# A change to a kernel

A Trainium2 kernel in raw Bass. Each change is traced through the code before it is run; then its result is given, and at the end why.

## The inputs

From the reference program:

~~~python
D_MODEL = 1024
BATCH = 1
SEQ = 512
DEPTH = 2
DEC_BATCH = 8
DEC_SEQ = 8
PAST_LEN = 4096
PAGE_SIZE = 128
HEAD_DIM = 64
H_A = 8
H_B = 8
H_C = D_MODEL // HEAD_DIM
D_A = H_A * HEAD_DIM
D_B = H_B * HEAD_DIM
D_C = H_C * HEAD_DIM
LORA_W = 64
LORA_A = 64
LORA_G = 128
RW_SPLITS = (D_A, 2 * D_A, 3 * D_A, 3 * D_A + LORA_W, 3 * D_A + LORA_W + LORA_A)
RW_COLS = 3 * D_A + LORA_W + LORA_A + LORA_G
FOX_COLS = 3 * D_B + H_B
EVEN_COLS = RW_COLS + FOX_COLS
ODD_COLS = 3 * D_C
D_FF = 4 * D_MODEL
DIL_PAIRS = ((128, 1), (512, 4), (2048, 16))
MAX_WINDOW = max(w for w, _ in DIL_PAIRS)
Q_BLOCK = 128
ROPE_THETA = 10000.0
NORM_EPS = 1e-6
LNX_EPS = 64e-5
ATTN_SCALE = HEAD_DIM ** -0.5
N_EVEN = (DEPTH + 1) // 2
N_ODD = DEPTH // 2
f32 = jnp.float32
kernel_name = "rwkv7_fox_dilated_hybrid_step"
~~~

The reference program's inputs, by name, type and shape:

~~~text
x_prompt: float32 [1, 512, 1024]
x_sample: float32 [8, 8, 1024]
cache_fox_k: float32 [1, 320, 128, 8, 64]
cache_fox_v: float32 [1, 320, 128, 8, 64]
cache_fox_logf: float32 [1, 320, 128, 8]
state_rwkv_wkv: float32 [1, 8, 8, 64, 64]
state_rwkv_shift: float32 [1, 8, 1792]
state_dil_k: float32 [1, 8, 2048, 16, 64]
state_dil_v: float32 [1, 8, 2048, 16, 64]
page_table: int32 [8, 32]
c_prompt: float32 [1, 1024]
c_sample: float32 [8, 1024]
ada_w: float32 [2, 2, 1024, 3072]
ada_b: float32 [2, 2, 3072]
norm_pre: float32 [2, 2, 1024]
norm_post: float32 [2, 2, 1024]
mlp_up: float32 [2, 1024, 4096]
mlp_down: float32 [2, 4096, 1024]
ev_w_in: float32 [1, 1024, 3336]
ev_w_out: float32 [1, 1024, 1024]
rw_mu: float32 [1, 1792]
rw_w0: float32 [1, 512]
rw_w2: float32 [1, 64, 512]
rw_a0: float32 [1, 512]
rw_a2: float32 [1, 64, 512]
rw_g2: float32 [1, 128, 512]
rw_k_k: float32 [1, 512]
rw_k_a: float32 [1, 512]
rw_r_k: float32 [1, 8, 64]
rw_lnx_w: float32 [1, 512]
rw_lnx_b: float32 [1, 512]
fox_b_f: float32 [1, 8]
od_w_in: float32 [1, 1024, 3072]
od_w_out: float32 [1, 1024, 1024]
~~~

## The kernel

This version passes the check below. Parts that the changes do not touch are left out, as marked.

~~~python
from contextlib import ExitStack
import numpy as np
import concourse.bass as bass
from concourse import mybir
P = 128
D = 1024
KC = D // P
NPR = 512
NSEQ, NNEW = 8, 8
NDEC = NSEQ * NNEW
TOK = NPR + NDEC
HALF = TOK // 2
NTILE = NPR // P
HD = 64
DA = 512
RWC, FXC, ODC = 14, 12, 24
RW_COLS = RWC * P
PAGES, PAGE = 32, 128
FF = 4096
# ... lines 20 to 23 left out
NW = 4
BODY = 8
WSCALE = 64.0
OUT_SCALE = (1 / WSCALE, 4 / WSCALE, 1 / WSCALE, 4 / WSCALE)
INV_SQRT_E = float(np.exp(np.float64(-0.5)))
F32 = mybir.dt.float32
F16 = mybir.dt.float16
# ... lines 31 to 35 left out
ds = bass.ds
def shape_constants():
# ... lines 38 to 77 left out
    odd = {}
# ... lines 79 to 87 left out
    odd["cos"] = np.tile(np.cos(ang.astype(np.float64)), (4, 1))
    odd["sin"] = np.tile(np.sin(ang.astype(np.float64)), (4, 1))
# ... lines 90 to 104 left out
    def pack(d):
        at, n = {}, 0
# ... lines 107 to 121 left out
    def __init__(self, eng, sem, start=0):
        self.eng, self.sem, self.base, self.n = eng, sem, start, 0
# ... lines 124 to 131 left out
def build_trunk(nc, I, O):
# ... lines 133 to 135 left out
    def sem(name):
        count[0] += 1
        live.append(nc.alloc_semaphore(name=f"{name}_{count[0]}"))
        return live[-1]
# ... lines 140 to 143 left out
    def clear_spent():
        if spent:
            nc.clear_and_free_semaphores(list(spent))
            spent.clear()
    def recycling(f):
        def g(*a, **k):
            mark = len(live)
            f(*a, **k)
            recycle(mark)
        return g
    def sb(scope, name, shape, dt=F32):
        count[0] += 1
        return scope.enter_context(nc.sbuf_tensor(f"{name}_{count[0]}", shape, dt))
    bank = [top.enter_context(nc.psum_tensor(f"bank{i}", [P, 512], F32)) for i in range(8)]
    flat = lambda t: t[:, :, :].rearrange("p a b -> p (a b)")
    (at_c, _), (at_rw, _), (at_od, _), _ = shape_constants()
    width = lambda at: sum(n for _, n in at.values())
    xT = sb(top, "xT", [P, KC, TOK])
    hT = sb(top, "hT", [P, KC, TOK])
    yT = sb(top, "yT", [P, KC, TOK])
    wring = [sb(top, f"wring{i}", [P, KC, P]) for i in range(NW)]
    cst = sb(top, "cst", [P, width(at_c)])
    C = {k: cst[:, o:o + n] for k, (o, n) in at_c.items()}
    mod = sb(top, "mod", [P, 96, 9])
# ... lines 168 to 170 left out
    std = sb(top, "std", [P, TOK])
    rstd = sb(top, "rstd", [P, TOK])
# ... lines 173 to 182 left out
    eps_rms, one_col, eps_lnx, tiny = (C["small"][:, j:j + 1] for j in range(4))
    passed = sem("passed")
    def wait_apart(eng, s, value):
        eng.wait_ge(s, value)
        eng.sem_inc(passed, 1)
    w_loaded = [sem(f"w_loaded{i}") for i in range(NW)]
    w_free = sem("w_free")
    def cols_of(w, first=0):
        v = w.rearrange("(k p) n -> p k n", p=P)
        return lambda kb, oc: v[:, kb * KC:(kb + 1) * KC, ds(first + oc * P, P)]
# ... lines 193 to 205 stand in the diff
            return seg_base[ODIN] + 2 * s - 3
        if k == ADA[3]:
            return seg_base[ODIN] + min(2 * s + 4, s + 24)
        return seg_base[k] + s
    def over_units(eng, lo, hi, one):
        loops = (hi - lo) // BODY
        if loops >= 2:
            with eng.Fori(0, loops) as i:
                for s in range(BODY):
                    one(i, lo + s)
# ... lines 216 to 218 left out
    def load_weights(eng, k, lo, hi):
        view, _, parts = segs[k]
        def one(i, s):
            u = place(k, s)
            wait_apart(eng, w_free, i * BODY + (u + 1))
            dst = wring[u % NW][:, :, :]
            if k in ADA:
                dst = dst.rearrange("p (a b) n -> p a (b n)", a=2)
            eng.dma_start(dst, view(s % parts, i * (BODY // parts) + s // parts)).then_inc(w_loaded[u % NW], 16)
        over_units(eng, lo, hi, one)
    def stream(eng, k):
        load_weights(eng, k, NW, segs[k][1])
        if k + 1 < len(segs):
            load_weights(eng, k + 1, 0, NW)
    def wait_weights(pe, k, i, s):
        u = place(k, s)
        pe.wait_ge(w_loaded[u % NW], i * (16 * BODY // NW) + 16 * (u // NW + 1))
        return wring[u % NW]
    def conditioning(subs, modrow):
        rows_ok, rows_out, mod_mm, mod_ok = (sem(n) for n in ("rows_ok", "rows_out", "mod_mm", "mod_ok"))
        def group(pe, sub, c):
            g = 6 * subs.index(sub) + c
            pe.wait_ge(rows_out, g + 1)
            for s in range(4 * c, 4 * c + 4):
                unit(pe, sub, s, bank[4 + g % 2])
        def unit(pe, sub, s, out):
            w = wait_weights(pe, ADA[sub], 0, s).rearrange("p (a b) n -> p a (b n)", a=2)
            for g in range(4):
                a, half = g % 2, g // 2
                last = nc.tensor.matmul(out[32 * g:32 * g + 32, 0:256], scT[:, 2 * (s % 4) + a, :], w[:, a, 256 * half:256 * half + 256],
                                        start=(s % 4 == 0), stop=(s % 4 == 3), tile_position=(0, 32 * g))
            last.then_inc(w_free, 1)
            if s % 4 == 3:
                pe.wait_ge(w_free, NW + place(ADA[sub], s) + 1)
                pe.sem_inc(rows_ok, 1)
        def copy_rows(eng, copy, sub, c):
# ... lines 255 to 259 left out
            copy(modrow[i % len(modrow)][:, 2 * P * c:2 * P * c + 2 * P], bank[4 + g % 2][:, 0:2 * P]).then_inc(rows_out, 1)
# ... lines 261 to 288 left out
    def load_and_turn(decay):
        with ExitStack() as sc:
# ... lines 291 to 301 left out
            t_ok, hi_ok, lo_ok, r_ok, r_out = (sem(n) for n in ("t_ok", "hi_ok", "lo_ok", "r_ok", "r_out"))
# ... lines 303 to 325 left out
                def _(sp):
                    sp.dma_start(crow[0:1, :], I["c_prompt"]).then_inc(c_in, 16)
                    sp.dma_start(crow[1:9, :], I["c_sample"]).then_inc(c_in, 16)
                    sp.dma_start(cst[:, :], I["cst_common"]).then_inc(cst_in, 16)
                    sp.dma_start(xrow[:, 0:4, :], I["x_prompt"][0].rearrange("(t p) n -> p t n", p=P)).then_inc(x_in, 16)
                    sp.dma_start(xrow[0:NDEC, 4, :], I["x_sample"].rearrange("b t n -> (b t) n")).then_inc(x_in, 16)
                    load_weights(sp, ADA[0], 0, NW)
                    sp.dma_start(pgc[:, :], I["cst_pages"]).then_inc(pg_in, 16)
                    stream(sp, ADA[0])
# ... lines 335 to 462 left out
                        cond["copy"](dve, nc.vector.tensor_copy, 0, c)
# ... lines 464 to 491 left out
                    nc.vector.scalar_tensor_tensor(pt_odd[:, :], pt_odd[:, :], C["place"][:, 0:1], pt_f[:, 0::2], ALU.mult, ALU.add).then_inc(pf_ok, 1)
                    dve.wait_ge(pf_ok, 3)
                    nc.vector.tensor_scalar(vrow_of[:, :], pt_odd[:, :], float(PAGE // 2), C["place"][:, 1:2], ALU.mult, ALU.add).then_inc(pf_ok, 1)
# ... lines 495 to 497 left out
    def dec(ap):
        return ap.rearrange("p (b t) -> p b t", b=NSEQ)
    def per_seq(j):
        return mod[:, j, 1:9].unsqueeze(2).to_broadcast([P, NSEQ, NNEW])
    def split_views(t):
        v = flat(t).bitcast(F16).rearrange("p (m k t) -> p m k t", m=2, t=TOK)
        return v[:, 0], v[:, 1]
    def ones_sums(pe, banks, src, start, stop):
        for h in range(2):
            last = nc.tensor.matmul(banks[h][:, 0:HALF], C["ones"], src[:, h * HALF:(h + 1) * HALF], start=start, stop=stop)
        return last
# ... lines 509 to 511 left out
    def inverse(dve, std_ok, done):
        for h in range(2):
            cols = slice(h * HALF, (h + 1) * HALF)
# ... lines 515 to 524 left out
    def renorm(sub, add, whole=False, root_known=False):
        high, rest = split_views(yT)
        std1, inv1, scaled, added, squared, sum2, std2, inv2 = (
            sem(n) for n in ("std1", "inv1", "scaled", "added", "squared", "sum2", "std2", "inv2"))
        smp, high_s, rest_s, u_ok, high_ok, rest_ok, whole_ok = (sem(n) for n in ("smp", "high_s", "rest_s", "u_ok", "high_ok", "rest_ok", "whole_ok"))
        B, A = 24 * sub, 24 * sub + 8
# ... lines 531 to 564 left out
        def on_dve(dve, splits):
# ... lines 566 to 586 left out
            nc.vector.tensor_tensor(rest[:, :, late], hT[:, :, late], high[:, :, late], ALU.subtract).then_inc(rest_s, 1)
# ... lines 588 to 598 left out
    def mixed_split():
        high, rest = split_views(hT)
        high_ok, rest_ok = sem("high_ok"), sem("rest_ok")
        def on_act(act, splits):
            splits()
            for k in range(KC):
                nc.scalar.copy(high[:, k, :], yT[:, k, :]).then_inc(high_ok, 1)
        def on_dve(dve, splits):
            splits()
            for k in range(KC):
                dve.wait_ge(high_ok, k + 1)
                nc.vector.tensor_tensor(rest[:, k, :], yT[:, k, :], high[:, k, :], ALU.subtract).then_inc(rest_ok, 1)
# ... lines 611 to 613 left out
    def project_gated(k, rhs, sub, before=None, sp_last=None):
        acc, sq = std, rstd
        G, scale = 24 * sub + 16, OUT_SCALE[sub]
        sq_a, sq_d, acc_ok = sem("sq_a"), sem("sq_d"), sem("acc_ok")
        def copy_act(act, oc, ps):
            act.wait_ge(acc_ok, oc + 1)
            nc.scalar.activation(sq[:, 0:HALF], ps[:, 0:HALF], ACT.Square, scale=scale).then_inc(sq_a, 1)
            return nc.scalar.mul(yT[:, oc, 0:HALF], ps[:, 0:HALF], mod[:, G + oc, 0:1])
        def copy_dve(dve, oc, ps):
            n = NPR - HALF
            dve.wait_ge(acc_ok, oc + 1)
            nc.vector.tensor_copy(sq[:, HALF:TOK], ps[:, 0:HALF]).then_inc(sq_d, 1)
            dve.wait_ge(sq_d, 2 * oc + 1)
            nc.vector.scalar_tensor_tensor(sq[:, HALF:TOK], sq[:, HALF:TOK], scale * scale, sq[:, HALF:TOK], ALU.mult, ALU.mult).then_inc(sq_d, 1)
            nc.vector.tensor_tensor(dec(yT[:, oc, NPR:TOK]), dec(ps[:, n:HALF]), per_seq(G + oc), ALU.mult).then_inc(smp_d, 1)
            return nc.vector.tensor_scalar(yT[:, oc, HALF:NPR], ps[:, 0:n], mod[:, G + oc, 0:1], None, ALU.mult)
        smp_d = sem("smp_d")
        def on_pool(pool):
            nc.gpsimd.memset(acc[:, :], 0.0).then_inc(acc_ok, 1)
            for oc in range(KC - 1):
                pool.wait_ge(acc_ok, oc + 1)
                pool.wait_ge(sq_a, oc + 1)
                pool.wait_ge(sq_d, 2 * oc + 2)
                nc.gpsimd.tensor_tensor(acc[:, :], acc[:, :], sq[:, :], ALU.add).then_inc(acc_ok, 1)
        def after_pe(pe):
            pe.wait_ge(acc_ok, KC)
            ones_sums(pe, bank[4:6], acc, True, False)
            pe.wait_ge(sq_a, KC)
            pe.wait_ge(sq_d, 2 * KC)
            ones_sums(pe, bank[4:6], sq, False, True)
        def after_dve(dve):
# ... lines 645 to 658 stand in the diff
            def with_next(eng, split, evacuate, first, extra, done):
                def one(i, s):
                    split(i, s + 1)
                    evacuate(i, s)
                    if s in extra:
                        extra[s](eng, done)
                def splits():
                    split(0, 0)
                    split(0, 1)
                if before:
                    first(eng, splits)
# ... lines 670 to 672 left out
                lo = 1 if before else 0
                if unrolled:
# ... lines 675 to 679 left out
            with nc.Block() as block:
                @block.sync
                def _(sp):
                    if on_sp:
                        on_sp(sp)
                    if load:
                        load(sp)
                    else:
                        stream(sp, k)
                    if sp_last:
                        sp_last(sp)
                @block.tensor
                def _(pe):
                    def room(i, s):
                        pe.wait_ge(w_free, i * BODY + (NW + place(k, s) + 1))
                        if s % parts == 0:
                            pe.wait_ge(act_out, out(i, s) + 1)
                            pe.wait_ge(dve_out, out(i, s) + 1)
                    def chunk(s, c):
                        b = 2 * (s // parts % 2)
                        for m, (w, x) in enumerate(((WH, high), (WH, rest), (WL, high))):
# ... lines 701 to 706 left out
                    def one(i, s):
                        room(i, s)
                        for c in range(KC):
                            if c == KC - 1 and s in pe_within:
                                if s + 1 < n:
                                    pe.wait_ge(w_free, NW + place(k, s + 1) + 1)
                                pe_within[s](pe)
                            last = chunk(s, c)
                        last.then_inc(unit_ok, 1)
# ... lines 716 to 718 left out
                    if before:
# ... lines 720 to 722 left out
                        for c in range(KC):
                            before["ready"](pe, c)
                            for s in range(2):
                                last = chunk(s, c)
                                if c == KC - 1:
                                    last.then_inc(unit_ok, 1)
# ... lines 729 to 736 left out
                def _(act):
                    act.sem_inc(unit_ok, 2)
                    act.sem_inc(act_out, 2)
                    def split(i, s):
                        w = wait_weights(act, k, i, s)
                        act.wait_ge(unit_ok, i * BODY + (s + 1))
                        nc.scalar.mul(WH[s % 2][:, :, :], w[:, :, :], WSCALE).then_inc(high_ok, 1)
                    def evacuate(i, s):
                        if s % parts < parts - 1:
                            return
                        act.wait_ge(unit_ok, i * BODY + (s + 3))
                        if single:
                            act.wait_ge(act_out, out(i, s) + 2)
                        copy_act(act, out(i, s), bank[2 * (s // parts % 2)]).then_inc(act_out, 1)
                    with_next(act, split, evacuate, before and before["act"], between.get("act", {}), act_out)
                    if after_act:
                        after_act(act)
                @block.vector
                def _(dve):
                    dve.sem_inc(dve_out, 2)
                    def split(i, s):
                        w = wring[place(k, s) % NW]
                        dve.wait_ge(high_ok, i * BODY + (s + 1))
                        nc.vector.scalar_tensor_tensor(WL[s % 2][:, :, :], w[:, :, :], WSCALE, WH[s % 2][:, :, :], ALU.mult, ALU.subtract).then_inc(w_free, 1)
                    def evacuate(i, s):
                        if s % parts < parts - 1:
                            return
                        dve.wait_ge(unit_ok, i * BODY + (s + 3))
                        if single:
                            dve.wait_ge(dve_out, out(i, s) + 2)
                        copy_dve(dve, out(i, s), bank[2 * (s // parts % 2) + 1]).then_inc(dve_out, 1)
                    with_next(dve, split, evacuate, before and before["dve"], between.get("dve", {}), dve_out)
                    if after_dve:
                        after_dve(dve)
                @block.gpsimd
                def _(pool):
                    clear_spent()
                    if on_pool:
                        on_pool(pool)
    def project_mixed(k, sub, sp_last=None):
        project_gated(k, split_views(hT), sub, before=mixed_split(), sp_last=sp_last)
    def scaled_copies(dst, scale=1 / WSCALE):
        return (lambda e, oc, ps: nc.scalar.mul(chunk_at(dst, oc, 0, HALF), ps[:, 0:HALF], scale),
                lambda e, oc, ps: nc.vector.tensor_scalar(chunk_at(dst, oc, HALF, TOK), ps[:, 0:HALF], scale, None, ALU.mult))
    def chunk_at(dst, oc, lo, hi):
        if isinstance(dst, tuple):
# ... lines 783 to 818 stand in the diff
        for src, c0, n, rows in jobs:
            for t in range(NTILE + 1):
                for q in range(0, n, 4):
                    groups.append((src, c0, q, t, rows))
        with nc.Block() as block:
            @block.tensor
            def _(pe):
                for g, (src, c0, q, t, rows) in enumerate(groups):
                    if g >= 4:
                        pe.wait_ge(d_out if g % 2 else a_out, (g - 4) // 2 + 1)
                    m = P if t < NTILE else NDEC
                    for j in range(4):
                        last = nc.tensor.transpose(bank[g % 4][0:m, j * P:(j + 1) * P], src[:, c0 + q + j, t * P:t * P + m], ident)
                    last.then_inc(turned, 1)
                if extra:
                    extra["pe"](pe)
            @block.scalar
            def _(act):
                for g, (src, c0, q, t, rows) in enumerate(groups):
                    if g % 2 == 0:
                        m = P if t < NTILE else NDEC
                        act.wait_ge(turned, g + 1)
                        nc.scalar.copy(rows(t)[0:m, q * P:(q + 4) * P], bank[g % 4][0:m, :]).then_inc(a_out, 1)
                if extra:
                    extra["act"](act)
            @block.vector
            def _(dve):
                for g, (src, c0, q, t, rows) in enumerate(groups):
                    if g % 2 == 1:
                        m = P if t < NTILE else NDEC
                        dve.wait_ge(turned, g + 1)
                        nc.vector.tensor_copy(rows(t)[0:m, q * P:(q + 4) * P], bank[g % 4][0:m, :]).then_inc(d_out, 1)
                if extra:
                    extra["dve"](dve, a_out)
            @block.sync
            def _(sp):
                if extra:
                    extra["sp"](sp, a_out, d_out)
    stored = sem("stored")
    n_stored = [0]
    def store(eng, dst, src):
        n_stored[0] += 1
        eng.dma_start(dst, src).then_inc(stored, 16)
# ... lines 862 to 866 left out
    def attend_prompt(npairs, qT, kT, vrows, chunk0, bias_of, scope, S, PT, late_mask=None, out_room=None, on_sp=None, on_pool=None):
# ... lines 868 to 949 left out
                def out(pr):
                    if out_room and pr == 0:
                        out_room(dve)
                    dve.wait_ge(o_ok, pr + 1)
                    nc.vector.tensor_copy(yT[:, chunk0 + pr, 0:NPR], mixed[:, :]).then_inc(scale_ok, 1)
                    dve.wait_ge(scale_ok, pr + 1)
                    nc.vector.tensor_tensor(yT[:, chunk0 + pr, 0:NPR], yT[:, chunk0 + pr, 0:NPR], total[:, :], ALU.mult).then_inc(oc_ok, 1)
# ... lines 957 to 991 left out
            def _(sp):
                on_sp(sp)
            @block.gpsimd
            def _(pool):
                for U in range(NU):
                    pr, qt = divmod(U, 4)
                    if on_pool and U == 2:
                        on_pool(pool)
                    pool.wait_ge(inv_ok, U + 1)
                    if qt == 0 and pr:
                        pool.wait_ge(sum_ok, pr)
                    for h in range(2):
                        nc.gpsimd.tensor_scalar(DG[h][:, qt, :], ident, rinv[:, U % SR, h:h + 1], None, ALU.mult).then_inc(dg_ok, 1)
    def attend_past(nt, E, TU, KR, VR, LEAD, chunk0, Q, KNEW, VNEW, load_k, load_v, bias_of, new_bias_of, K_home, k_in, V_home=(), v_first=(), LANDED=16, V_LANDED=16):
        QB, QH, QL = Q
# ... lines 1007 to 1024 left out
        with ExitStack() as sc:
# ... lines 1026 to 1057 left out
            def take_v(eng, t):
# ... lines 1059 to 1065 left out
                dst, landed, _ = v_home(t)
                load_v(eng, t, dst, landed)
            with nc.Block() as block:
                @block.sync
                def _(sp):
                    for t in range(KR, NT_):
                        sp.wait_ge(kt_ok, (t - KR + 1) * TU)
                        load_k(sp, t, K[t % KR], k_in[t % KR])
                    for x in range(VR, nt):
                        if x < VR + KR or x in late:
                            take_v(sp, LAST + x)
                @block.gpsimd
                def _(pool):
                    for t in range(NT_):
                        if t % nt == VR - 1:
                            s = t // nt
                            pool.wait_ge(cmx_ok, 2 * s + 2)
                            nc.gpsimd.partition_all_reduce(amx[:, s % 2, :], cmx[:, s % 2, :], P, RMAX).then_inc(amx_ok, 1)
                        x = t - LAST
                        if t >= len(V_home) and (x < VR or (x >= VR + KR and x not in late)):
                            take_v(pool, t)
                @block.tensor
                def _(pe):
                    def turn(n):
                        t, part = divmod(n, TU)
# ... lines 1091 to 1117 left out
                    def values(m):
# ... lines 1119 to 1127 left out
                        for u in range(u0, u0 + SG):
                            n = s * nu + u
                            t, part = divmod(n, TU)
# ... lines 1131 to 1166 left out
                def _(act):
                    def high(n):
                        i = n % NB
                        act.wait_ge(kt_ok, n + 1)
                        if n >= NB:
                            act.wait_ge(sc_ok, n - NB + 1)
                        nc.scalar.copy(KH[i][:, :], turned[n % NT][:, :]).then_inc(hi_out, 1)
# ... lines 1174 to 1185 left out
                def _(dve):
                    def low(n):
                        i = n % NB
                        dve.wait_ge(hi_out, n + 1)
                        nc.vector.tensor_tensor(KL[i][:, :], turned[n % NT][:, :], KH[i][:, :], ALU.subtract).then_inc(lo_out, 1)
                    def half(g):
# ... lines 1192 to 1260 left out
                    for vb in range(2 * E):
                        nb = 4 // E
                        for half_ in range(E):
                            for hp in range(2):
                                c, col = chunk0 + 4 * half_, NPR + vb * nb * 8
                                src = bank[vb][64 * hp:64 * hp + 64, :].rearrange("d (b e j r) -> d e j b r", b=nb, e=E, j=4)[:, half_, :, :, 8 * hp:8 * hp + 8]
                                dst = yT[64 * hp:64 * hp + 64, c:c + 4, col:col + nb * 8].rearrange("d j (b q) -> d j b q", b=nb)
                                nc.vector.tensor_copy(dst, src).then_inc(back_out, 1)
                    dve.wait_ge(back_out, 4 * E * E)
    def query_steps(Q, src, halves):
        dst, high, rest = Q
# ... lines 1272 to 1289 left out
    def fox(decay):
        with ExitStack() as outer:
            QB, QH, QL = [sb(outer, n, [P, NSEQ, 4, 16], dt) for n, dt in (("QB", F32), ("QH", F16), ("QL", F16))]
# ... lines 1293 to 1327 left out
            with ExitStack() as sc:
# ... lines 1329 to 1331 left out
                t1, t2 = hT[0:8, 0, :], hT[0:8, 1, :]
# ... lines 1333 to 1336 left out
                first = renorm(0, False, whole=True, root_known=True)
                steps = query_steps((QB, QH, QL), qkT, 1)
# ... lines 1339 to 1423 left out
                attend_prompt(4, qkT[:, 0:4, :], qkT[:, 4:8, :], vrows, 4, lambda h, n: NB[:, h, 0:n], sc,
                              [sb(sc, f"S{i}", [P, 2, NPR]) for i in range(3)], [sb(sc, f"PT{i}", [P, 2, 13, P]) for i in range(2)], C["causal"],
                              on_sp=first_reads, on_pool=first_values)
# ... lines 1427 to 1431 left out
    def rwkv():
        with ExitStack() as sc:
# ... lines 1434 to 1439 left out
            S = [sb(sc, f"S{i}", [P, 4, 64]) for i in range(2)]
# ... lines 1441 to 1517 left out
                def _(sp):
                    store(sp, O["shift_p"], lst[0:1, :])
                    store(sp, O["shift_s"], lst[1:9, :])
                    load_weights(sp, ADA[1], NW, 24)
                    load_weights(sp, ADA[2], 0, 24)
                    load_weights(sp, EVOUT, 0, NW)
# ... lines 1524 to 1671 left out
            with nc.Block() as block:
                @block.sync
                def _(sp):
                    sp.dma_start(s0v[:, :, :, :], I["state_rwkv_wkv"][0].rearrange("b h v k -> v b h k")).then_inc(s0_in, 16)
                @block.tensor
                def _(pe):
# ... lines 1678 to 1685 left out
                    def matrices(t):
                        for half in range(2):
# ... lines 1688 to 1692 left out
                            for pr in (2 * half, 2 * half + 1):
                                for j, v in enumerate((kdT, bdT)):
                                    for q, hp in ((0, 0), (1, 1), (0, 1), (1, 0)):
                                        if q in chunks(t):
                                            at = 256 * (pr % 2) + 128 * j
# ... lines 1698 to 1747 left out
                    def pairs(q):
# ... lines 1749 to 1979 left out
            with nc.Block() as block:
                @block.sync
                def _(sp):
                    sp.wait_ge(f_d, 4)
                    sp.wait_ge(f_a, 5)
                    store(sp, O["wkv_s"].rearrange("b h v k -> v b h k"), sout.rearrange("p b (h k) -> p b h k", h=8))
                    store(sp, O["wkv_p"].rearrange("h v k -> v h k"), pout.rearrange("p (h k) -> p h k", h=8))
                @block.tensor
                def _(pe):
# ... lines 1989 to 2008 left out
                    for j in range(4):
                        for b in (2 * j, 2 * j + 1):
                            for a in range(4):
                                at = (b % 2) * 256 + a * 64
# ... lines 2013 to 2067 left out
                def _(act):
# ... lines 2069 to 2074 left out
                    def affine(c):
                        act.wait_ge(scaled, c + 1)
                        nc.scalar.activation(y[:, c, 0:NPR], y[:, c, 0:NPR], ACT.Identity, bias=vec[:, V_LB + c:V_LB + c + 1],
                                             scale=vec[:, V_LW + c:V_LW + c + 1]).then_inc(shifted, 1)
# ... lines 2079 to 2100 left out
                    nc.scalar.activation(z[:, :, new], bank[7][:, 0:256].rearrange("p (a t) -> p a t", a=4), ACT.Sqrt, bias=eps_lnx,
                                         scale=1.0 / HD).then_inc(root, 1)
# ... lines 2103 to 2197 left out
    def dilated():
        with ExitStack() as outer:
            odd_consts = sb(outer, "odd_consts", [P, width(at_od)])
            R = {k: odd_consts[:, o:o + n] for k, (o, n) in at_od.items()}
            QB, QH, QL = [sb(outer, n, [P, 2 * NSEQ, 4, 16], dt) for n, dt in (("QBd", F32), ("QHd", F16), ("QLd", F16))]
# ... lines 2203 to 2226 left out
            with ExitStack() as sc:
# ... lines 2228 to 2230 left out
                steps = query_steps((QB, QH, QL), qkT, 2)
                def load_both(sp):
                    rest = sorted([(place(ODIN, s), ODIN, s) for s in range(NW, ODC)] + [(place(ADA[3], s), ADA[3], s) for s in range(24)])
# ... lines 2234 to 2299 left out
                S = [spare[:, 3584:4608].rearrange("p (h n) -> p h n", h=2)] + [sb(sc, f"Sd{i}", [P, 2, NPR]) for i in range(2)]
# ... lines 2301 to 2305 left out
    def add_and_store():
        std1, inv1, scaled, added, turned, row_a, smp_a = (sem(n) for n in ("std1", "inv1", "scaled", "added", "turned", "row_a", "smp_a"))
        with ExitStack() as sc:
            rows = sb(sc, "orows", [P, 5, D])
            out = O["y_prompt"].rearrange("(t p) n -> p t n", p=P)
            with nc.Block() as block:
                @block.scalar
                def _(act):
                    roots(act, bank[4:6], std1)
                    for c in range(KC):
                        act.wait_ge(turned, c + 1)
                        nc.scalar.copy(rows[:, 0:NTILE, c * P:(c + 1) * P], bank[c % 2][:, :].rearrange("p (t n) -> p t n", t=NTILE)).then_inc(row_a, 1)
                        nc.scalar.copy(rows[0:NDEC, NTILE, c * P:(c + 1) * P], bank[2 + c % 2][0:NDEC, 0:P]).then_inc(smp_a, 1)
                @block.vector
                def _(dve):
                    inverse(dve, std1, inv1)
                    add_chunks(dve, scaled, added)
                    dve.wait_ge(added, KC)
                @block.tensor
                def _(pe):
                    for c in range(KC):
                        pe.wait_ge(added, c + 1)
                        if c >= 2:
                            pe.wait_ge(row_a, c - 1)
                            pe.wait_ge(smp_a, c - 1)
                        for t in range(NTILE):
                            nc.tensor.transpose(bank[c % 2][:, t * P:(t + 1) * P], xT[:, c, t * P:(t + 1) * P], ident)
                        nc.tensor.transpose(bank[2 + c % 2][0:NDEC, 0:P], xT[:, c, NPR:TOK], ident).then_inc(turned, 1)
                @block.sync
                def _(sp):
                    for c in range(2, KC + 1, 2):
                        cols = slice((c - 2) * P, c * P)
                        sp.wait_ge(row_a, c)
                        store(sp, out[:, :, cols], rows[:, 0:NTILE, cols])
                        sp.wait_ge(smp_a, c)
                        store(sp, O["y_sample"][:, cols], rows[0:NDEC, NTILE, cols])
                    all_stored(sp)
    with top:
        with ExitStack() as even:
            decay = sb(even, "decay", [P, NSEQ, 8, PAGES])
# ... lines 2346 to 2355 stand in the diff
        "mlp_up", "mlp_down", "ev_w_in", "ev_w_out", "rw_mu", "rw_w0", "rw_w2", "rw_a0", "rw_a2", "rw_g2", "rw_k_k",
        "rw_k_a", "rw_r_k", "rw_lnx_w", "rw_lnx_b", "fox_b_f", "od_w_in", "od_w_out"]
_OUTS = [("y_prompt", (512, 1024), (1, 512, 1024)), ("y_sample", (64, 1024), (8, 8, 1024)),
         ("fox_k_p", (512, 512), (1, 1, 512, 8, 64)), ("fox_v_p", (512, 512), (1, 1, 512, 8, 64)), ("fox_logf_p", (512, 8), (1, 1, 512, 8)),
         ("fox_k_s", (64, 512), (1, 8, 8, 8, 64)), ("fox_v_s", (64, 512), (1, 8, 8, 8, 64)), ("fox_logf_s", (64, 8), (1, 8, 8, 8)),
         ("wkv_p", (8, 64, 64), (1, 1, 8, 64, 64)), ("wkv_s", (8, 8, 64, 64), (1, 8, 8, 64, 64)),
         ("shift_p", (1, 1792), (1, 1, 1792)), ("shift_s", (8, 1792), (1, 8, 1792)),
         ("dil_k_p", (512, 1024), (1, 1, 512, 16, 64)), ("dil_v_p", (512, 1024), (1, 1, 512, 16, 64)),
         ("dil_k_s", (64, 1024), (1, 8, 8, 16, 64)), ("dil_v_s", (64, 1024), (1, 8, 8, 16, 64))]
def kernel(**inputs):
# ... lines 2366 to 2373 left out
    for name, (_, a) in zip(("cst_common", "cst_rwkv", "cst_odd", "cst_pages"), shape_constants()):
        arrays[f"in_{name}"] = a
        ins[name] = nc.dram_tensor(f"in_{name}", a.shape, F32, kind="ExternalInput").ap()
    for name, shape, _ in _OUTS:
# ... lines 2378 to 2381 left out
~~~

## The check

Each version is built for the chip and then run in the instruction-level simulator with its race detector on. The run must end, and the outputs must be finite and agree with the reference within bounds. A version can fail by a data race, a semaphore race, a deadlock, NaN or inf, wrong values, a read of memory that it has not written, or a refusal by the build. The simulator fills memory that was never written with NaN and refuses most reads of bytes that still belong to an earlier tile.

## Change 1, to the kernel above

~~~diff
--- before.py
+++ after.py
@@ -193,13 +193,18 @@
     def quarter_rows_of(w):
         v = w.rearrange("(s a p) n -> p s a n", p=P, a=2)
         return lambda kb, oc: v[:, kb, :, ds(oc * 512, 512)]
+    def row_blocks_of(w, half):
+        v = w.rearrange("(k p) n -> p k n", p=P)
+        return lambda a, o: v[:, (2 * half + a // 2) * KC:(2 * half + a // 2 + 1) * KC, ds(o * (2 * P) + a % 2 * P, P)]
+    def mlp_segs(l):
+        up, down = I["mlp_up"][l], I["mlp_down"][l]
+        return [seg for half in range(2) for seg in ((cols_of(up, half * FF // 2), FF // P // 2, 1), (row_blocks_of(down, half), FF // P // 2, 4))]
     ada = [(quarter_rows_of(I["ada_w"][l, b]), 24, 4) for l in range(2) for b in range(2)]
     segs = [ada[0], (cols_of(I["ev_w_in"][0], RW_COLS), FXC, 1), (cols_of(I["ev_w_in"][0]), RWC, 1), *ada[1:3],
-            (cols_of(I["ev_w_out"][0]), 8, 1), (cols_of(I["mlp_up"][0]), 32, 1), (cols_of(I["mlp_down"][0]), 32, 4),
-            (cols_of(I["od_w_in"][0]), ODC, 1), ada[3], (cols_of(I["od_w_out"][0]), 8, 1),
-            (cols_of(I["mlp_up"][1]), 32, 1), (cols_of(I["mlp_down"][1]), 32, 4)]
-    ADA, FOXIN, RWIN = (0, 3, 4, 9), 1, 2
-    EVOUT, UP0, DOWN0, ODIN, ODOUT, UP1, DOWN1 = 5, 6, 7, 8, 10, 11, 12
+            (cols_of(I["ev_w_out"][0]), 8, 1), *mlp_segs(0),
+            (cols_of(I["od_w_in"][0]), ODC, 1), ada[3], (cols_of(I["od_w_out"][0]), 8, 1), *mlp_segs(1)]
+    ADA, FOXIN, RWIN = (0, 3, 4, 11), 1, 2
+    EVOUT, UP0, ODIN, ODOUT, UP1 = 5, 6, 10, 12, 13
     seg_base = [sum(n for _, n, _ in segs[:i]) for i in range(len(segs))]
     def place(k, s):
         if k == ODIN and s > 3:
@@ -645,14 +650,14 @@
             dve.wait_ge(smp_d, KC)
         project_split(k, rhs, copy_act, copy_dve, after_pe=after_pe, after_dve=after_dve, on_pool=on_pool, before=before, unrolled=True,
                       sp_last=sp_last)
-    def project_split(k, rhs, copy_act, copy_dve, after_pe=None, after_act=None, after_dve=None, on_pool=None, on_sp=None, act_done=None, single=False, before=None,
+    def project_split(k, rhs, copy_act, copy_dve, after_pe=None, after_act=None, after_dve=None, on_pool=None, on_sp=None, act_done=None, dve_done=None, single=False, before=None,
                       unrolled=False, sp_last=None, between=None, load=None):
         high, rest = rhs
         _, n, parts = segs[k]
         out = lambda i, s: i * (BODY // parts) + s // parts
         between = between or {}
-        unit_ok, high_ok, dve_out = sem("unit_ok"), sem("high_ok"), sem("dve_out")
-        act_out = act_done or sem("act_out")
+        unit_ok, high_ok = sem("unit_ok"), sem("high_ok")
+        act_out, dve_out = act_done or sem("act_out"), dve_done or sem("dve_out")
         with ExitStack() as sc:
             WH = [sb(sc, f"WH{i}", [P, KC, P], F16) for i in range(2)]
             WL = [sb(sc, f"WL{i}", [P, KC, P], F16) for i in range(2)]
@@ -783,36 +788,243 @@
             first, last, n = dst
             dst, oc = (first, oc) if oc < n else (last, oc - n)
         return dst[:, ds(oc, 1), lo:hi].rearrange("p a n -> p (a n)")
-    def mlp(up, down, sub):
+    PRODUCTS = (0, 1, 3, 6, 4, 5, 2)
+    def up_half(k, UC, before):
+        pairs = FF // P // 4
+        part = lambda j, c, m: UC[:, (7 * j + c) * 2 + m, :]
+        IN_ORDER = (0, 1, 2, 4, 6, 5, 3)
+        relu_a, relu_d, b_a, b_d, b22, t_ok, hi_ok, lo_ok = (sem(n) for n in ("relu_a", "relu_d", "b_a", "b_d", "b22", "t_ok", "hi_ok", "lo_ok"))
         with ExitStack() as sc:
-            uT = sb(sc, "uT", [P, FF // P, TOK])
-            high, rest = split_views(uT)
             ra, rd = sb(sc, "ra", [P, HALF]), sb(sc, "rd", [P, HALF])
-            qa, qd = sb(sc, "qa", [P, HALF]), sb(sc, "qd", [P, HALF])
-            relu_a, relu_d, sq_a, high_a, rest_a = (sem(n) for n in ("relu_a", "relu_d", "sq_a", "high_a", "rest_a"))
-            def act_copy(e, oc, ps):
+            B = [[sb(sc, f"B{g}{q}", [P, HALF]) for q in range(4)] for g in range(2)]
+            T = [[sb(sc, f"T{g}{q}", [P, HALF]) for q in range(4)] for g in range(2)]
+            def source(j, c):
+                b11, b12, b21, b22_ = B[j % 2]
+                t1, t2, t3, t4 = T[j % 2]
+                return (b11, b21, b22_, t4, t1, t2, t3)[c]
+            def high(act, j, orders):
+                for n in orders:
+                    c = IN_ORDER[n]
+                    if c < 2:
+                        act.wait_ge(b_a, 2 + 2 * j + c + 1)
+                    elif c == 2:
+                        act.wait_ge(b22, j + 1)
+                    elif c == 3:
+                        act.wait_ge(b_d, 2 + 2 * j + 2)
+                    else:
+                        act.wait_ge(t_ok, 3 * j + {4: 1, 6: 2, 5: 3}[c])
+                    nc.scalar.copy(part(j, c, 0), source(j, c)[:, :]).then_inc(hi_ok, 1)
+            def act_copy(act, oc, ps):
+                j, odd = oc // 2, oc % 2
+                if j:
+                    high(act, j - 1, range(4, 7) if odd else range(4))
+                if j >= 2 and not odd:
+                    act.wait_ge(b_d, 2 + 2 * (j - 1))
+                    act.wait_ge(lo_ok, 7 * (j - 1))
+                act.wait_ge(b_a, 2 + oc)
                 nc.scalar.activation(ra[:, :], ps[:, 0:HALF], ACT.Relu, scale=0.5 / WSCALE).then_inc(relu_a, 1)
-                e.wait_ge(relu_a, oc + 1)
-                e.wait_ge(rest_a, oc + 1)
-                nc.scalar.activation(qa[:, :], ra[:, :], ACT.Square).then_inc(sq_a, 1)
-                e.wait_ge(sq_a, oc + 1)
-                return nc.scalar.copy(chunk_at(high, oc, 0, HALF), qa[:, :])
+                act.wait_ge(relu_a, oc + 1)
+                return nc.scalar.activation(B[j % 2][2 * odd][:, :], ra[:, :], ACT.Square)
+            def dve_copy(dve, oc, ps):
+                j, odd = oc // 2, oc % 2
+                b11, b12, b21, b22_ = B[j % 2]
+                t1, t2, t3, t4 = T[j % 2]
+                dve.wait_ge(b_d, 2 + oc)
+                nc.vector.tensor_scalar(rd[:, :], ps[:, 0:HALF], 0.0, 0.5 / WSCALE, ALU.max, ALU.mult).then_inc(relu_d, 1)
+                if j >= 2 and not odd:
+                    dve.wait_ge(hi_ok, 7 * (j - 1))
+                    dve.wait_ge(lo_ok, 7 * (j - 1))
+                dve.wait_ge(relu_d, oc + 1)
+                if not odd:
+                    return nc.vector.tensor_tensor(b12[:, :], rd[:, :], rd[:, :], ALU.mult)
+                nc.vector.tensor_tensor(b22_[:, :], rd[:, :], rd[:, :], ALU.mult).then_inc(b22, 1)
+                dve.wait_ge(b_d, 2 + 2 * j + 1)
+                dve.wait_ge(b_a, 2 + 2 * j + 2)
+                nc.vector.tensor_tensor(t1[:, :], b12[:, :], b11[:, :], ALU.subtract).then_inc(t_ok, 1)
+                dve.wait_ge(b22, j + 1)
+                nc.vector.tensor_tensor(t3[:, :], b22_[:, :], b12[:, :], ALU.subtract).then_inc(t_ok, 1)
+                dve.wait_ge(t_ok, 3 * j + 1)
+                nc.vector.tensor_tensor(t2[:, :], b22_[:, :], t1[:, :], ALU.subtract).then_inc(t_ok, 1)
+                dve.wait_ge(t_ok, 3 * j + 3)
+                return nc.vector.tensor_tensor(t4[:, :], b21[:, :], t2[:, :], ALU.subtract)
             def on_pool(pool):
-                pool.sem_inc(rest_a, 1)
-                with pool.Fori(0, FF // P) as oc:
-                    wait_apart(pool, high_a, oc + 3)
-                    nc.gpsimd.tensor_tensor(chunk_at(rest, oc, 0, HALF), qa[:, :], chunk_at(high, oc, 0, HALF), ALU.subtract).then_inc(rest_a, 1)
-            def dve_copy(e, oc, ps):
-                nc.vector.tensor_scalar(rd[:, :], ps[:, 0:HALF], 0.0, 0.5 / WSCALE, ALU.max, ALU.mult).then_inc(relu_d, 1)
-                e.wait_ge(relu_d, oc * 3 + 1)
-                nc.vector.tensor_tensor(qd[:, :], rd[:, :], rd[:, :], ALU.mult).then_inc(relu_d, 1)
-                e.wait_ge(relu_d, oc * 3 + 2)
-                nc.vector.tensor_copy(chunk_at(high, oc, HALF, TOK), qd[:, :]).then_inc(relu_d, 1)
-                e.wait_ge(relu_d, oc * 3 + 3)
-                return nc.vector.tensor_tensor(chunk_at(rest, oc, HALF, TOK), qd[:, :], chunk_at(high, oc, HALF, TOK), ALU.subtract)
-            project_split(up, split_views(yT), act_copy, dve_copy, on_pool=on_pool, act_done=high_a, single=True,
-                          before=renorm(sub, True))
-            project_gated(down, (high, rest), sub)
+                for j in range(pairs):
+                    for n, c in enumerate(IN_ORDER):
+                        pool.wait_ge(hi_ok, 7 * j + n + 1)
+                        nc.gpsimd.tensor_tensor(part(j, c, 1), source(j, c)[:, :], part(j, c, 0), ALU.subtract).then_inc(lo_ok, 1)
+                pool.wait_ge(lo_ok, 7 * pairs)
+            project_split(k, split_views(yT), act_copy, dve_copy, on_pool=on_pool, act_done=b_a, dve_done=b_d, before=before, unrolled=True,
+                          after_act=lambda act: high(act, pairs - 1, range(7)))
+    def down_half(k, UC, sub, final):
+        NP_, SLOTS, AHEAD = KC // 2, 6, 3
+        supers = 2 * NP_
+        steps = 7 * supers
+        at = {i: n for n, i in enumerate(PRODUCTS)}
+        acc, sq = std, rstd
+        G, scale = 24 * sub + 16, OUT_SCALE[sub]
+        NE = 9 if final else 7
+        s_ok, hi_ok, lo_ok, prod_ok, snap, ev, sq_ok, gated, smp_ok, acc_ok = (
+            sem(n) for n in ("s_ok", "hi_ok", "lo_ok", "prod_ok", "snap", "ev", "sq_ok", "gated", "smp_ok", "acc_ok"))
+        with ExitStack() as sc:
+            WH = [sb(sc, f"WH{i}", [P, 4, P], F16) for i in range(SLOTS)]
+            WL = [sb(sc, f"WL{i}", [P, 4, P], F16) for i in range(SLOTS)]
+            S = {i: sb(sc, f"Sum{i}", [P, 4, P]) for i in (2, 4, 5, 6)}
+            p1, u2, u3, u4 = (sb(sc, n, [P, HALF]) for n in ("p1", "u2", "u3", "u4"))
+            CT = sb(sc, "CT", [P, 2, TOK])
+            def raw(t, i):
+                w0, w1 = (wring[place(k, 2 * t + e) % NW] for e in range(2))
+                return {0: w0[:, 0:KC:2, :], 1: w0[:, 1:KC:2, :], 3: w1[:, 1:KC:2, :], "a21": w1[:, 0:KC:2, :]}[i]
+            def source(p):
+                t, i = p // 7, PRODUCTS[p % 7]
+                return S[i][:, :, :] if i in S else raw(t, i)
+            with nc.Block() as block:
+                @block.sync
+                def _(sp):
+                    stream(sp, k)
+                @block.gpsimd
+                def _(pool):
+                    clear_spent()
+                    for t in range(supers):
+                        for e in range(2):
+                            wait_weights(pool, k, 0, 2 * t + e)
+                        if t:
+                            pool.wait_ge(lo_ok, 7 * (t - 1) + at[6] + 1)
+                        nc.gpsimd.tensor_tensor(S[6][:, :, :], raw(t, 0), raw(t, "a21"), ALU.subtract).then_inc(s_ok, 1)
+                        if t:
+                            pool.wait_ge(lo_ok, 7 * (t - 1) + at[4] + 1)
+                        nc.gpsimd.tensor_tensor(S[4][:, :, :], raw(t, "a21"), raw(t, 3), ALU.add).then_inc(s_ok, 1)
+                        if t:
+                            pool.wait_ge(lo_ok, 7 * (t - 1) + at[5] + 1)
+                        pool.wait_ge(s_ok, 4 * t + 2)
+                        nc.gpsimd.tensor_tensor(S[5][:, :, :], S[4][:, :, :], raw(t, 0), ALU.subtract).then_inc(s_ok, 1)
+                        if t:
+                            pool.wait_ge(lo_ok, 7 * (t - 1) + at[2] + 1)
+                        pool.wait_ge(s_ok, 4 * t + 3)
+                        nc.gpsimd.tensor_tensor(S[2][:, :, :], raw(t, 1), S[5][:, :, :], ALU.subtract).then_inc(s_ok, 1)
+                        pool.wait_ge(s_ok, 4 * t + 4)
+                        pool.wait_ge(lo_ok, 7 * t + 3)
+                        pool.sem_inc(w_free, 2)
+                @block.scalar
+                def _(act):
+                    def high(p):
+                        t, n = divmod(p, 7)
+                        if n < 3:
+                            for e in range(2):
+                                wait_weights(act, k, 0, 2 * t + e)
+                        else:
+                            act.wait_ge(s_ok, 4 * t + n - 2)
+                        if p >= SLOTS:
+                            act.wait_ge(prod_ok, p - SLOTS + 1)
+                        nc.scalar.mul(WH[p % SLOTS][:, :, :], source(p), WSCALE).then_inc(hi_ok, 1)
+                    def keep_first(q):
+                        act.wait_ge(prod_ok, 7 * (2 * q + 1) + 1)
+                        if q:
+                            act.wait_ge(ev, NE * (q - 1) + 2)
+                        nc.scalar.copy(p1[:, :], bank[0][:, 0:HALF]).then_inc(snap, 1)
+                    def gate(q):
+                        for e in range(2):
+                            oc = 2 * q + e
+                            act.wait_ge(ev, NE * q + 8 + e)
+                            act.wait_ge(acc_ok, oc + 1)
+                            nc.scalar.activation(sq[:, :], CT[:, e, :], ACT.Square, scale=scale).then_inc(sq_ok, 1)
+                            nc.scalar.mul(yT[:, oc, 0:NPR], CT[:, e, 0:NPR], mod[:, G + oc, 0:1]).then_inc(gated, 1)
+                    for p in range(steps + 7):
+                        if p < steps:
+                            high(p)
+                        q, n = divmod(p - AHEAD, 14)
+                        if 0 <= q < NP_ and n == 7:
+                            keep_first(q)
+                        q, n = divmod(p - AHEAD, 14)
+                        if final and q >= 1 and n == 1:
+                            gate(q - 1)
+                @block.vector
+                def _(dve):
+                    def low(p):
+                        dve.wait_ge(hi_ok, p + 1)
+                        nc.vector.scalar_tensor_tensor(WL[p % SLOTS][:, :, :], source(p), WSCALE, WH[p % SLOTS][:, :, :], ALU.mult, ALU.subtract).then_inc(lo_ok, 1)
+                    def out(q, e, h):
+                        cols = slice(h * HALF, (h + 1) * HALF)
+                        return CT[:, e, cols] if final else hT[:, 2 * q + e, cols]
+                    def add(dst, a, i):
+                        nc.vector.tensor_tensor(dst, a[:, :], bank[i][:, 0:HALF], ALU.add).then_inc(ev, 1)
+                    def first_sum(q):
+                        dve.wait_ge(prod_ok, 7 * (2 * q + 1) + at[1] + 1)
+                        dve.wait_ge(snap, q + 1)
+                        if final and q:
+                            dve.wait_ge(gated, 2 * q)
+                            dve.wait_ge(smp_ok, 2 * q)
+                        add(out(q, 0, 0), p1, 1)
+                    def middle_sums(q):
+                        dve.wait_ge(prod_ok, 7 * (2 * q + 1) + at[5] + 1)
+                        add(u2[:, :], p1, 5)
+                        dve.wait_ge(ev, NE * q + 2)
+                        add(u3[:, :], u2, 6)
+                        dve.wait_ge(ev, NE * q + 3)
+                        add(out(q, 1, 0), u3, 3)
+                        add(out(q, 1, 1), u3, 4)
+                        add(u4[:, :], u2, 4)
+                    def last_sum(q):
+                        dve.wait_ge(prod_ok, 7 * (2 * q + 1) + at[2] + 1)
+                        dve.wait_ge(ev, NE * q + 6)
+                        add(out(q, 0, 1), u4, 2)
+                        if final:
+                            dve.wait_ge(ev, NE * q + 7)
+                            for e in range(2):
+                                nc.vector.tensor_tensor(CT[:, e, :], CT[:, e, :], hT[:, 2 * q + e, :], ALU.add).then_inc(ev, 1)
+                            for e in range(2):
+                                dve.wait_ge(ev, NE * q + 8 + e)
+                                nc.vector.tensor_tensor(dec(yT[:, 2 * q + e, NPR:TOK]), dec(CT[:, e, NPR:TOK]), per_seq(G + 2 * q + e), ALU.mult).then_inc(smp_ok, 1)
+                    def squares(q):
+                        for e in range(2):
+                            oc = 2 * q + e
+                            dve.wait_ge(sq_ok, oc + 1)
+                            dve.wait_ge(acc_ok, oc + 1)
+                            nc.vector.tensor_tensor(acc[:, :], acc[:, :], sq[:, :], ALU.add).then_inc(acc_ok, 1)
+                    if final:
+                        nc.vector.memset(acc[:, :], 0.0).then_inc(acc_ok, 1)
+                    for p in range(steps + 7):
+                        if p < steps:
+                            low(p)
+                        q, n = divmod(p - AHEAD, 14)
+                        if 0 <= q < NP_:
+                            if n == 7 + at[1]:
+                                first_sum(q)
+                            if n == 7 + at[5]:
+                                middle_sums(q)
+                            if n == 7 + at[2]:
+                                last_sum(q)
+                        if final and q >= 1 and n == 3:
+                            squares(q - 1)
+                    if final:
+                        dve.wait_ge(smp_ok, KC)
+                        dve.wait_ge(acc_ok, KC + 1)
+                    else:
+                        dve.wait_ge(ev, NE * NP_)
+                @block.tensor
+                def _(pe):
+                    free = {0: (snap, 1, 1), 1: (ev, NE, 1), 3: (ev, NE, 4), 6: (ev, NE, 3), 4: (ev, NE, 6), 5: (ev, NE, 2), 2: (ev, NE, 7)}
+                    for p in range(steps):
+                        t, i = p // 7, PRODUCTS[p % 7]
+                        q, kb = divmod(t, 2)
+                        pe.wait_ge(lo_ok, p + 1)
+                        if kb == 0 and q:
+                            s_, per, n = free[i]
+                            pe.wait_ge(s_, per * (q - 1) + n)
+                        for jj in range(4):
+                            for m, (w, x) in enumerate(((WH, 0), (WH, 1), (WL, 0))):
+                                last = nc.tensor.matmul(bank[i][:, 0:HALF], w[p % SLOTS][:, jj, :], UC[:, (7 * (4 * kb + jj) + i) * 2 + x, :],
+                                                        start=(kb == 0 and jj == 0 and m == 0), stop=(kb == 1 and jj == 3 and m == 2))
+                        last.then_inc(prod_ok, 1)
+                    if final:
+                        pe.wait_ge(acc_ok, KC + 1)
+                        ones_sums(pe, bank[4:6], acc, True, True)
+    def mlp(first, sub):
+        with ExitStack() as sc:
+            UC = sb(sc, "UC", [P, FF // P // 4 * 14, HALF], F16)
+            up_half(first, UC, renorm(sub, True))
+            down_half(first + 1, UC, sub, False)
+            up_half(first + 2, UC, None)
+            down_half(first + 3, UC, sub, True)
     def turn_rows(jobs, extra=None):
         turned, a_out, d_out = sem("row_turned"), sem("row_a"), sem("row_d")
         groups = []
@@ -2346,10 +2558,10 @@
             recycling(load_and_turn)(decay)
             recycling(fox)(decay)
         recycling(rwkv)()
-        recycling(mlp)(UP0, DOWN0, 1)
+        recycling(mlp)(UP0, 1)
         recycling(dilated)()
         recycling(project_mixed)(ODOUT, 2)
-        recycling(mlp)(UP1, DOWN1, 3)
+        recycling(mlp)(UP1, 3)
         recycling(add_and_store)()
 _INS = ["x_prompt", "x_sample", "cache_fox_k", "cache_fox_v", "cache_fox_logf", "state_rwkv_wkv", "state_rwkv_shift",
         "state_dil_k", "state_dil_v", "page_table", "c_prompt", "c_sample", "ada_w", "ada_b", "norm_pre", "norm_post",
~~~

### Trace

1. The hunks in order.
 - Segments: adds `row_blocks_of` and `mlp_segs`. Each MLP becomes four segments of 16 units, and the indices become ADA[3]=11, ODIN=10, ODOUT=12, UP1=13.
 - `project_split`: gains `dve_done`, so `dve_out` may be a passed semaphore.
 - `up_half`: adds B and T tiles (two sets of four), `UC`, and the semaphores `b_a`, `b_d`, `b22`, `t_ok`, `hi_ok`, `lo_ok`.
 - `down_half`: adds six-slot WH/WL, sums S, banks 0 to 6, p1/u2/u3/u4/CT, and the semaphores `snap`, `ev`, `sq_ok`, `gated`, `smp_ok`, `acc_ok`.
 - `mlp` and its two calls take the first segment only.

2. Segment indices. The list is ada0, fox, rw, ada1, ada2, evout (5), four MLP (6 to 9), od_in (10), ada3 (11), od_out (12), four MLP (13 to 16). The names agree. For down, `parts`=4, so unit s gives a=s%4, o=s//4. Unit 5 has a=1, o=1: row block 2*half, columns 256+128. Super t holds units 2t and 2t+1 and `divmod(t, 2)` gives (q, kb); the last super, t=7, gives q=3, kb=1. For up half 1 the columns start at 2048, and the last unit ends at 4096. All in bounds.

3. Loader. `load_weights(k, NW, 16)` has 12//8=1 loop, so no Fori. Does `w_free` still balance? Pool adds 2 per super after `lo_ok >= 7t+3`, which covers products 0, 1 and 3, the ones that read raw weights, and after `s_ok >= 4t+4`, which covers its own sums. Slot reuse is closed.

4. Algebra. The sources are b11, b21, b22, t4=b21-t2, t1=b12-b11, t2=b22-t1, t3=b22-b12. The weight sums are S4=a21+a22, S5=S4-a11, S6=a11-a21, S2=a12-S5. The outputs are p0+p1; u2=p0+p5; u3=u2+p6; u3+p3; u3+p4; u4=u2+p4; u4+p2. This is Winograd's form with the sign of t4 turned to match the addition of p3. `UC` has 8*14=112 rows and the largest index is (7*7+6)*2+1=111. The values are right if reached.

5. `up_half` order. `b_a` and `b_d` start at 2. For j=0, oc=1, DVE waits `b_d >= 3` (b12) and `b_a >= 4` (b11, b21), then t1, t3 and t2 raise `t_ok` to 3. `high` waits 1, 2, 3 for c=4, 6, 5, matching that order. At j=2 ACT waits `b_d >= 4` and `lo_ok >= 7`, so pair 0's readers are done before B[0] is overwritten; DVE waits `hi_ok >= 7` and `lo_ok >= 7`. Could ACT block here? Pair 0's highs were all issued in j=1's two calls, so no. At the last pair, `after_act` issues seven highs and Pool ends on `lo_ok >= 56`. Closed.

6. Space. `UC` takes 112*288*2=64512 bytes against the old uT's 73728. `down_half` adds 12288+8192+4608+4608=29696, for 94208 in all against the old up stage's 86528. Growth is 7680 bytes; allocations above and in the other phases are left out, so no total can be formed.

7. `down_half` products, non-final. ACT's `high(p)` waits product p-6. `keep_first(0)` falls at p=10 and waits `prod_ok >= 8`; PE needs low(7), already issued. DVE's `first_sum(0)` at p=11 waits 9, `middle_sums` at p=15 waits 13, `last_sum` at p=16 waits 14. All need lows already issued. PE at p=16 (bank 3, q=1) waits `ev >= 4`, from the middle sums at p=15. The `free` counts 1, 4, 3, 6, 2, 7 name the last DVE read of each bank, and bank 0 uses `snap`. The non-final half runs through: ev ends at 28, which DVE waits for. Each bank holds one accumulation group, so its start flag, which by the Trainium skill's PSUM page clears the whole bank's bits, touches no other group.

8. Final half, extra work. `acc_ok` is raised by DVE's memset (to 1) and by each add in `squares`. ACT's `gate(q)` runs for both e:
 `act.wait_ge(ev, NE * q + 8 + e)`
 `act.wait_ge(acc_ok, oc + 1)`
 For q=0, e=0 it needs ev 8 and acc_ok 1. `last_sum(0)` on DVE is at p=16, so ev reaches 9, and acc_ok is 1 from the memset. `sq_ok` becomes 1.
 For e=1, oc=1, it needs `acc_ok >= 2`.

9. Can acc_ok reach 2 while ACT stands there? The second increment is the first add in `squares(0)`. ACT calls `gate(q - 1)` at n==1: p-3=15, so p=18, right after `high(18)`. DVE calls `squares(q - 1)` at n==3: p-3=17, so p=20, after `low(19)` and `low(20)`. `low(19)` begins with `dve.wait_ge(hi_ok, 20)`. After `high(18)`, hi_ok can be at most 19, because `high(19)` sits behind `gate(0)` in ACT's stream.

10. Is there another source of either count? `hi_ok` in this function is raised only by ACT's `high`; `acc_ok` only by DVE. Neither Pool nor PE raises them. The six slots do not help, since the missing instruction is ACT's next high, not a free slot. The queues keep program order: the Trainium skill's PSUM page calls the ScalarE and VectorE queues strict FIFO. So ACT waits for acc_ok 2, DVE waits for hi_ok 20, and each needs the other. PE then stops at p=19 on `lo_ok >= 20`.

11. The other final-half places. The end counts agree: acc_ok reaches 1+8=9=KC+1, and `squares(3)` falls at p=62, the last trip. `first_sum(1)` would wait gated 2 and smp_ok 2 at p=25, never reached. No bank or tile conflict appears there.

12. Weighing. Addressing, algebra, the up half and the non-final down half hold on the printed lines. The ACT/DVE cycle in the first `down_half(..., final=True)` depends on no timing and is met on every schedule. A build refusal over unseen space or semaphore totals remains only a possibility. The forecast is that the run stops in the first MLP's final half, ACT in `gate(0)` and DVE before `low(19)`.

Verdict before the run: it deadlocks (chance of passing: 3 in 100).

### Result

The version deadlocked.

~~~text
DeadlockException: Deadlock detected!
simulate(): machine quiescent with 9 timeline(s) still parked — deadlock:
  Core 0: ACT waits for DVE, DVE waits for ACT.
  The program has branches, so an instruction said to be still to come may never run.
  Core 0: ACT is stuck at I-25059 (Activation, kernel.py:929): acc_ok_447 (Sem143) is 1 and must be >= 2. DVE I-25288 (TensorTensor, kernel.py:982) would add 1, but comes 3 instructions after I-25283, where DVE is stuck; 7 more instructions would add to it.
  Core 0: DVE is stuck at I-25283 (TensorScalarPtr, kernel.py:944): hi_ok_439 (Sem201) is 19 and must be >= 20. ACT I-25063 (Activation, kernel.py:918) would add 1, but comes 3 instructions after I-25059, where ACT is stuck; 36 more instructions would add to it.
  Core 0: PE is stuck at I-25706 (EventSemaphore, just before kernel.py:1015): lo_ok_440 (Sem202) is 19 and must be >= 20. DVE I-25283 (TensorScalarPtr, kernel.py:944) would add 1, but DVE is stuck at it; 36 more instructions would add to it.
  Core 0: SP is stuck at I-24842 (EventSemaphore, just before kernel.py:232): w_free_28 (Sem105) is 164 and must be >= 165. PL I-24928 (EventSemaphore, just before kernel.py:892) would add 2, but comes 4 instructions after I-24921, where PL is stuck; 108 more instructions would add to it.
  Core 0: PL is stuck at I-24921 (Eve
~~~

## Trying a fix

Steps 9 and 10 found this: ACT waits for `acc_ok_447` 2 with 1, DVE for `hi_ok_439` 20 with 19. `squares` must follow the same turn's `low`, so `n == 3` becomes 1. Nothing printed waits for the last two `gated` counts; ACT now does. The PL line is cut.

~~~diff
--- before.py
+++ after.py
@@ -938,4 +938,6 @@
                         if final and q >= 1 and n == 1:
                             gate(q - 1)
+                    if final:
+                        act.wait_ge(gated, KC)
                 @block.vector
                 def _(dve):
@@ -994,5 +996,5 @@
                             if n == 7 + at[2]:
                                 last_sum(q)
-                        if final and q >= 1 and n == 3:
+                        if final and q >= 1 and n == 1:
                             squares(q - 1)
                     if final:
~~~

After `high(18)` ACT squares e=0; DVE has passed `low(18)`, adds it and raises `acc_ok` to 2, which frees e=1. The later turns repeat this at p=32, 46 and 60, all inside the 63 trips. `gated` ends at 8, so the added wait passes. A wrong value or a race in the rest of the final half, its `ones_sums` or the second MLP is the main risk left. Chance of passing: 85 in 100.

The patched version passed the check.

The run confirms that no other fault in the final half or the second MLP stops the check; the patched version was not run on a chip. The patch cures the cycle and keeps the single `sq`. It gives up two `low` calls ahead of `squares`. "must follow the same turn's `low`" is too strong: `n == 0` also precedes `low(19)`. The `gated` wait was not tested alone and is not shown to be needed.

## Why change 1 failed

The deciding rule comes from the code: every increment that could end either wait stands behind the other engine's blocked instruction. In the kernel before the change, `project_gated` added the squares of the first seven chunks on Pool. Its stream there held only `clear_spent()`, the memset of `acc` and those adds, so no wait on a weight split stood before an add. The Trainium skill's PSUM page calls the ScalarE and VectorE queues strict FIFO, and its hang page names unsatisfiable semaphore waits as a cause, so a chip would hang too (not run).

The trace in hindsight. The forecast was right. Steps 8 to 10 decided it, and step 9 set the two call positions against `low(19)`. Step 1 is wrong in one detail: `up_half` does not add `UC`, which `mlp` allocates and passes to both halves. The message bears out step 10's stop of PE as well. Step 6's doubt about space is settled for the build, since the program was built and simulated; that step could form no total because the other allocations are left out. The patched version, which changes only the trip of `squares` and adds ACT's last wait on `gated`, bears out the other places of steps 2 to 5, 7 and 11 as far as the check goes.

To carry over. When work of two engines is interleaved by trip number and one waits for the other to free a buffer, compare the trip of the freeing step with the trip of the waiting step, and see whether the freeing engine must first pass a wait that the blocked engine feeds.
